# A change to a kernel

A Trainium2 kernel in Tile for eight cores. Each change is traced through the code before it is run; then its result is given, and at the end why.

## The inputs

From the reference program:

~~~python
D_MODEL = 1024
BATCH = 1
SEQ = 2048
DEPTH = 1
CHUNK = 64
Q_BLOCK = 2 * CHUNK
CONV_WIDTH = 31
D_CONV = D_MODEL // 2
SB_HEADS = 8
SB_HEAD_DIM = 64
D_SB = SB_HEADS * SB_HEAD_DIM
EPS = 1e-6
IN_SIZES = (2 * D_CONV, D_CONV, D_SB, D_SB, D_SB, D_SB, D_MODEL, D_MODEL)
D_IN = sum(IN_SIZES)
IN_SPLITS = tuple(int(i) for i in np.cumsum(IN_SIZES)[:-1])
kernel_name = "hybrid_conformer_conv_stickbreaking_gated"
_drawn_inputs = setup_float32
def setup_float32(seed: int = 0) -> dict:
    key = jax.random.key(0)
    ks = jax.random.split(key, 16)
    f32 = jnp.float32
    x = jax.random.normal(ks[0], (BATCH, SEQ, D_MODEL), f32)
    c = jax.random.normal(ks[1], (BATCH, D_MODEL), f32)
    w_ada = jax.random.normal(ks[2], (DEPTH, D_MODEL, 3 * D_MODEL), f32) * (0.1 * D_MODEL ** -0.5)
    b_small = 0.02 * jax.random.normal(ks[3], (DEPTH, 3 * D_MODEL), f32)
    b_ada = b_small + jnp.concatenate(
        [jnp.zeros((DEPTH, 2 * D_MODEL), f32), jnp.ones((DEPTH, D_MODEL), f32)], axis=-1)
    norm_g = 1.0 + 0.02 * jax.random.normal(ks[4], (DEPTH, D_MODEL), f32)
    w_in = jax.random.normal(ks[5], (DEPTH, D_MODEL, D_IN), f32) * D_MODEL ** -0.5
    q_gain = 1.0 + 0.02 * jax.random.normal(ks[6], (DEPTH, SB_HEAD_DIM), f32)
    k_gain = 1.0 + 0.02 * jax.random.normal(ks[7], (DEPTH, SB_HEAD_DIM), f32)
    w_dw = jax.random.normal(ks[8], (DEPTH, CONV_WIDTH, D_CONV), f32) * CONV_WIDTH ** -0.5
    b_dw = 0.02 * jax.random.normal(ks[9], (DEPTH, D_CONV), f32)
    ln_g = 1.0 + 0.02 * jax.random.normal(ks[10], (DEPTH, D_CONV), f32)
    ln_b = 0.02 * jax.random.normal(ks[11], (DEPTH, D_CONV), f32)
    w_conv_out = jax.random.normal(ks[12], (DEPTH, D_CONV, D_MODEL), f32) * D_CONV ** -0.5
    w_sb_out = jax.random.normal(ks[13], (DEPTH, D_SB, D_MODEL), f32) * D_SB ** -0.5
    w_out = jax.random.normal(ks[14], (DEPTH, D_MODEL, D_MODEL), f32) * D_MODEL ** -0.5
    return {"x": x, "c": c, "w_ada": w_ada, "b_ada": b_ada, "norm_g": norm_g, "w_in": w_in,
            "q_gain": q_gain, "k_gain": k_gain, "w_dw": w_dw, "b_dw": b_dw, "ln_g": ln_g,
            "ln_b": ln_b, "w_conv_out": w_conv_out, "w_sb_out": w_sb_out, "w_out": w_out}
def setup_float32(seed=0):
    import zlib
    import numpy as np
    out = dict(_drawn_inputs(seed))
    spreads = {}
    factors = {'norm_g': 6.537, 'q_gain': 8.0, 'k_gain': 8.0, 'b_dw': 7.866, 'ln_g': 8.0, 'ln_b': 8.0}
    for name, (base, spread) in spreads.items():
        noise = np.random.default_rng([zlib.crc32(name.encode()), seed]).standard_normal(out[name].shape)
        drawn = base * np.exp(spread * noise) if base else spread * noise
        out[name] = __import__('jax').numpy.asarray(drawn.astype(out[name].dtype))
    for name, factor in factors.items():
        out[name] = (out[name] * factor).astype(out[name].dtype)
    return out
def setup_inputs():
    return {k: jnp.asarray(v).astype(jnp.bfloat16) for k, v in setup_float32(0).items()}
~~~

## The kernel

This version passes the check below. Lines that stand in the diff are not repeated here, as marked.

~~~python
# ... lines 1 to 5 stand in the diff
BF = mybir.dt.bfloat16
# ... lines 7 to 12 stand in the diff
def input_shard_spec():
    cores = ("core_a", "core_b", "hbm")
    return {
        "w_ada": (None, None, cores),
        "b_ada": (None, cores),
    }
def _consts():
    eye = np.eye(128, dtype=np.float32)
# ... lines 21 to 106 stand in the diff
        DVE.tensor_mul(cact[:], csg[:], cc[:])
# ... lines 108 to 114 stand in the diff
            (sem,) = col.sems
            inc = col.remote_dma_broadcast_einops(
                mod24[:],
                modr[:].rearrange("o (j e) -> o j e", e=128),
                remote_sem=sem,
# ... lines 120 to 214 stand in the diff
                    PE.matmul(
                        vps[:, i, :],
                        lhsT=wqkv[:, k, 1024 + 128 * m : 1152 + 128 * m],
                        rhs=hrev(k),
# ... lines 219 to 256 stand in the diff
            for k in range(8):
                PE.matmul(
                    b_ps[:], lhsT=wglu[:, k, 512 + 128 * t : 640 + 128 * t], rhs=hT[:, k, :], start=k == 0, stop=k == 7
# ... lines 260 to 289 stand in the diff
                proj256(m_ps[:, i, :], wm, 256 * hp + 128 * i)
            ACT.activation(sm[:, 2 * hp : 2 * hp + 2, :], m_ps[:], ACTF.Sigmoid)
        uc = pl.tile([128, 4, 256], F32, name="uc")
        ucb = pl.tile([128, 4, 256], BF, name="ucb")
        def conv(t):
            c_ps = mm.tile([128, 2, 128], F32, name="c_ps", tag="mm")
            uv = u[:, t, :].rearrange("p (a c) -> p a c", a=2)
# ... lines 297 to 304 stand in the diff
            for t in range(4):
                PE.matmul(mean[:], lhsT=on512, rhs=ucb[:, t, :], start=t == 0, stop=t == 3)
            xsq = pl.tile([128, 4, 256], BF, name="xsq")
            for t in range(4):
                DVE.tensor_sub(uc[:, t, :], uc[:, t, :], mean[:])
                ACT.activation(xsq[:, t, :], uc[:, t, :], ACTF.Square)
            var = mm.tile([128, 256], F32, name="var", tag="mm")
# ... lines 312 to 320 stand in the diff
                ACT.activation(
                    sl[:], uc[:, t, :], ACTF.Sigmoid, scale=cols[:, 12 + t : 13 + t], bias=cols[:, 16 + t : 17 + t]
                )
                DVE.tensor_scalar(
                    uc[:, t, :], uc[:, t, :], cols[:, 12 + t : 13 + t], cols[:, 16 + t : 17 + t], op0=ALU.mult, op1=ALU.add
# ... lines 326 to 349 stand in the diff
                    j = 16 + 4 * q + i
                    PE.matmul(
                        g_ps[:, 128 * i : 128 * i + 128],
                        lhsT=ef[0:24, j : j + 1].broadcast_to([24, 128]),
                        rhs=mod24[:],
# ... lines 355 to 373 stand in the diff
            POOL.memset(s[:, 0:1], 1.0)
            for c in range(0, nb, 4):
                n = min(4, nb - c)
# ... lines 377 to 389 stand in the diff
            POOL.tensor_sub(w[:, 0:n0], s[:, 0:n0], s[:, 1 : 1 + n0])
            o_ps = op_.tile([128, 64], F32, name="o_ps", tag="o")
            for c in range(0, nb, 8):
                n = min(8, nb - c)
                tp = tpp.tile([128, 1024], BF, name="wt_ps", tag="tp")
                for i in range(n):
# ... lines 396 to 404 stand in the diff
                        o_ps[:],
                        lhsT=wt[:, 128 * i : 128 * i + 128],
                        rhs=vsb[:, T - b, :],
                        start=b == 0,
                        stop=b == nb - 1,
                    )
            ob = pl.tile([128, 64], BF, name="ob", tag="ob", bufs=2)
            DVE.tensor_copy(ob[:], o_ps[:])
            ot = op_.tile([64, 128], BF, name="ot", tag="o")
            PE.transpose(ot[:], ob[:], rev)
            DVE.tensor_copy(osend[T // 8][:, T % 8, :], ot[:])
        late = {}
        def open_late():
            t = pw.tile([128, 16384], BF, name="late", tag="slotm")
            late["fall"] = t[:, 0:8192].rearrange("p (r d) -> p r d", r=8)
            late["fin"] = [t[:, 8192:9216], t[:, 9216:10240]]
            late["orecv"] = [t[0:64, 10240 + 1024 * i : 11264 + 1024 * i].rearrange("p (r d) -> p r d", r=8) for i in range(2)]
# ... lines 422 to 435 stand in the diff
            for b in range(2):
                DVE.tensor_mul(og[64 * b : 64 * b + 64], orv[:, :, b, :], gv[:, :, b, ts_])
            yT = late["yT"][a]
            fin = late["fin"][a]
            fall = late["fall"]
            for q in range(2):
                y_ps = mm.tile([128, 4, 128], F32, name="yb_ps", tag="mm")
                for i in range(4):
                    c0 = 512 * q + 128 * i
                    for k in range(4):
                        PE.matmul(
                            y_ps[:, i, :], lhsT=wsb[:, k, c0 : c0 + 128], rhs=og[:, k, :], start=k == 0, stop=k == 3
                        )
                tmp = pl.tile([128, 4, 128], F32, name="ytmp", tag="ytmp", bufs=2)
                DVE.tensor_mul(tmp[:], y_ps[:], sm[:, 8 + 4 * q : 12 + 4 * q, ts_])
                DVE.tensor_add(yT[:, 4 * q : 4 * q + 4, :], tmp[:], yam[:, 4 * q : 4 * q + 4, ts_])
            for q in range(2):
                f_ps = mm.tile([128, 512], F32, name="f_ps", tag="mm")
                qs = slice(512 * q, 512 * q + 512)
                PE.matmul(f_ps[:], lhsT=eye, rhs=xt[:, a, qs], start=True, stop=False)
                for k in range(8):
                    PE.matmul(f_ps[:], lhsT=yT[:, k, :], rhs=wo[:, k, qs], start=False, stop=k == 7)
                if q == 0:
                    ACT.copy(fin[:, qs], f_ps[:])
                else:
# ... lines 461 to 511 stand in the diff
~~~

## The check

Each version is built for the chip and then run in the instruction-level simulator with its race detector on. The run must end, and the outputs must be finite and agree with the reference within bounds. A version can fail by a data race, a semaphore race, a deadlock, NaN or inf, wrong values, a read of memory that it has not written, or a refusal by the build. The simulator fills memory that was never written with NaN and refuses most reads of bytes that still belong to an earlier tile. Tile gives a tile its slot at its first write; tiles of one tag take their slots in the order in which the code first writes them, while other ready work may be reordered; a deadlock over slots is found when the kernel is built.

## Change 1, to the kernel above

~~~diff
--- before.py
+++ after.py
@@ -1,5 +1,6 @@
 import numpy as np
 import ml_dtypes
+from contextlib import ExitStack
 import concourse.bass as bass
 import concourse.tile as tile
 from concourse import mybir
@@ -7,6 +8,7 @@
 F32 = mybir.dt.float32
 ACTF = mybir.ActivationFunctionType
 ALU = mybir.AluOpType
+AX = mybir.AxisListType
 EPS = 1e-6
 NC = 8
 GROUPS = [list(range(NC))]
@@ -21,86 +23,67 @@
     rev = eye[::-1].copy()
     a = np.arange(128)
     mask = np.where(a[None, :] > a[:, None], 0.0, -30000.0).astype(np.float32)
-    bd = np.zeros((128, 128), np.float32)
-    bd[:64, :64] = 1.0 / 64
-    bd[64:, 64:] = 1.0 / 64
     ones = np.full((128, 128), 1.0 / 512, np.float32)
-    return np.concatenate([eye, rev, mask, bd, ones], axis=1).astype(ml_dtypes.bfloat16)
+    return np.concatenate([eye, rev, mask, ones], axis=1).astype(ml_dtypes.bfloat16)
 def kernel(tc, ins, outs):
     nc = tc.nc
     PE, ACT, DVE, POOL, SP = nc.tensor, nc.scalar, nc.vector, nc.gpsimd, nc.sync
     out = outs[0]
-    x = ins["x"][0].rearrange("(n h) d -> n h d", h=32)
+    x32 = ins["x"][0].rearrange("(n h) d -> n h d", h=32)
+    x128 = ins["x"][0].rearrange("(n h) d -> n h d", h=128)
     w_in = ins["w_in"][0].rearrange("(k p) n -> p k n", p=128)
     consts = nc.inline_tensor(_consts(), name="kconsts")
-    eyef = nc.inline_tensor(np.eye(128, dtype=np.float32), name="keyef")
+    eyef = nc.inline_tensor(np.eye(24, dtype=np.float32), name="keyef")
     flags = np.ones((NC, 128, 1), np.float32)
     flags[0] = 0.0
     flagt = nc.inline_tensor(flags, name="kflags")
-    pid = SP.partition_id()
-    from contextlib import ExitStack
-    es = ExitStack()
-    with es:
+    with ExitStack() as es:
         pw = es.enter_context(tc.sbuf_pool(name="pw", bufs=1))
         mm = es.enter_context(tc.psum_pool(name="mm", bufs=2))
-        xt = pw.tile([128, 2, 1024], BF, name="xt")
-        xh = pw.tile([64, 1024], BF, name="xh")
-        x128 = ins["x"][0].rearrange("(n h) d -> n h d", h=128)
-        SP.dma_start(out=xt[:, 0, :], in_=x128[bass.ds(pid, 1), :, :].rearrange("a p d -> (a p) d"))
-        SP.dma_start(out=xt[:, 1, :], in_=x128[bass.ds(pid + 8, 1), :, :].rearrange("a p d -> (a p) d"))
         early = tc.sbuf_pool(name="early", bufs=1)
         pe_ = early.__enter__()
+        cc = pe_.tile([128, 8], BF, name="cc")
+        ACT.dma_start(out=cc[:], in_=ins["c"][0].rearrange("(p k) -> p k", k=8))
         wada = pe_.tile([128, 8, 384], BF, name="wada")
-        SP.dma_start(out=wada[:], in_=ins["w_ada"][0].rearrange("(p k) n -> p k n", k=8))
-        cc = pe_.tile([128, 8], BF, name="cc")
-        POOL.dma_start(out=cc[:], in_=ins["c"][0].rearrange("(p k) -> p k", k=8))
+        wa = ins["w_ada"][0].rearrange("(p k) n -> p k n", k=8)
+        for h in range(2):
+            ACT.dma_start(out=wada[:, 4 * h : 4 * h + 4, :], in_=wa[:, 4 * h : 4 * h + 4, :])
         bada = pe_.tile([1, 384], BF, name="bada")
-        POOL.dma_start(out=bada[:], in_=ins["b_ada"][:, :])
-        SP.dma_start(
-            out=xh[0:32, :], in_=x[bass.ds((pid * 4 + 63) % 64, 1), :, :].rearrange("a p d -> (a p) d")
-        )
-        SP.dma_start(out=xh[32:64, :], in_=x[bass.ds(pid * 4 + 31, 1), :, :].rearrange("a p d -> (a p) d"))
-        kc = pw.tile([128, 640], BF, name="kc")
-        POOL.dma_start(out=kc[:], in_=consts[:, :])
+        ACT.dma_start(out=bada[:], in_=ins["b_ada"][:, :])
+        kc = pw.tile([128, 512], BF, name="kc")
+        ACT.dma_start(out=kc[:], in_=consts[:, :])
         eye = kc[:, 0:128]
         rev = kc[:, 128:256]
         maskb = kc[:, 256:384]
-        bd64 = kc[:, 384:512]
-        on512 = kc[:, 512:640]
-        ef = pw.tile([128, 128], F32, name="ef")
+        on512 = kc[:, 384:512]
+        pid = SP.partition_id()
+        xt = pw.tile([128, 2, 1024], BF, name="xt")
+        xh = pe_.tile([64, 1024], BF, name="xh")
+        SP.dma_start(out=xt[:, 0, :], in_=x128[bass.ds(pid, 1), :, :].rearrange("a p d -> (a p) d"))
+        SP.dma_start(out=xt[:, 1, :], in_=x128[bass.ds(pid + 8, 1), :, :].rearrange("a p d -> (a p) d"))
+        rows = pe_.tile([22, 128], BF, name="rows")
+        ef = pw.tile([24, 24], F32, name="ef")
+        POOL.dma_start(out=rows[0:8, :], in_=ins["norm_g"][0].rearrange("(a b) -> a b", b=128))
         POOL.dma_start(out=ef[:], in_=eyef[:, :])
-        flag = pw.tile([128, 1], F32, name="flag")
-        SP.dma_start(out=flag[:], in_=flagt[bass.ds(pid, 1), :, :].rearrange("a p d -> (a p) d"))
-        rows = pe_.tile([22, 128], BF, name="rows")
-        POOL.dma_start(out=rows[0:8, :], in_=ins["norm_g"][0].rearrange("(a b) -> a b", b=128))
+        POOL.dma_start(out=rows[20:21, 0:64], in_=ins["q_gain"][:, :])
+        POOL.dma_start(out=rows[21:22, 0:64], in_=ins["k_gain"][:, :])
+        POOL.dma_start(out=rows[20:21, 64:128], in_=ins["q_gain"][:, :])
+        POOL.dma_start(out=rows[21:22, 64:128], in_=ins["k_gain"][:, :])
         POOL.dma_start(out=rows[8:12, :], in_=ins["b_dw"][0].rearrange("(a b) -> a b", b=128))
         POOL.dma_start(out=rows[12:16, :], in_=ins["ln_g"][0].rearrange("(a b) -> a b", b=128))
-        POOL.dma_start(out=rows[16:20, :], in_=ins["ln_b"][0].rearrange("(a b) -> a b", b=128))
-        POOL.dma_start(out=rows[20:21, 0:64], in_=ins["q_gain"][:, :])
-        POOL.dma_start(out=rows[20:21, 64:128], in_=ins["q_gain"][:, :])
-        POOL.dma_start(out=rows[21:22, 0:64], in_=ins["k_gain"][:, :])
-        POOL.dma_start(out=rows[21:22, 64:128], in_=ins["k_gain"][:, :])
         wdwr = pe_.tile([31, 512], BF, name="wdwr")
-        POOL.dma_start(out=wdwr[:], in_=ins["w_dw"][0])
-        wqkv = pe_.tile([128, 8, 1536], BF, name="wqkv")
-        for k in range(8):
-            SP.dma_start(out=wqkv[:, k, :], in_=w_in[:, k, 1536:3072])
-        wglu = pw.tile([128, 8, 1024], BF, name="wglu", tag="slotg")
-        for k in range(0, 8, 2):
-            SP.dma_start(out=wglu[:, k : k + 2, :], in_=w_in[:, k : k + 2, 0:1024])
-        wga = pw.tile([128, 8, 512], BF, name="wga")
-        SP.dma_start(out=wga[:], in_=w_in[:, :, 1024:1536])
-        wgb = pw.tile([128, 8, 512], BF, name="wgb")
-        SP.dma_start(out=wgb[:], in_=w_in[:, :, 3072:3584])
-        wm = pw.tile([128, 8, 2048], BF, name="wm", tag="slotm")
-        for k in range(8):
-            SP.dma_start(out=wm[:, k, :], in_=w_in[:, k, 3584:5632])
-        wco = pw.tile([128, 4, 1024], BF, name="wco")
-        SP.dma_start(out=wco[:], in_=ins["w_conv_out"][0].rearrange("(k p) n -> p k n", p=128))
-        wsb = pw.tile([128, 4, 1024], BF, name="wsb")
-        SP.dma_start(out=wsb[:], in_=ins["w_sb_out"][0].rearrange("(k p) n -> p k n", p=128))
+        ACT.dma_start(out=rows[16:20, :], in_=ins["ln_b"][0].rearrange("(a b) -> a b", b=128))
+        ACT.dma_start(out=wdwr[:], in_=ins["w_dw"][0])
+        wqkv = pw.tile([128, 8, 1536], BF, name="wqkv", tag="slotm")
+        modr = pe_.tile([1, 384], F32, name="modr")
+        for k in range(2):
+            SP.dma_start(out=wqkv[:, k, 0:1024], in_=w_in[:, k, 1536:2560])
         p1 = tc.psum_pool(name="p1", bufs=1)
         pp = p1.__enter__()
+        epst = pw.tile([128, 1], F32, name="epst")
+        DVE.memset(epst[:], EPS)
+        zero = pw.tile([128, 1], F32, name="zero")
+        DVE.memset(zero[:], 0.0)
         csg = pe_.tile([128, 8], F32, name="csg")
         ACT.activation(csg[:], cc[:], ACTF.Sigmoid)
         cact = pe_.tile([128, 8], BF, name="cact")
@@ -108,7 +91,6 @@
         mod_ps = mm.tile([1, 384], F32, name="mod_ps", tag="mm")
         for k in range(8):
             PE.matmul(mod_ps[:], lhsT=cact[:, k : k + 1], rhs=wada[:, k, :], start=k == 0, stop=k == 7)
-        modr = pe_.tile([1, 384], F32, name="modr")
         DVE.tensor_add(modr[:], mod_ps[:], bada[:])
         mod24 = pw.tile([24, 128], F32, name="mod24")
         with tc.collective(replica_groups=GROUPS, shared_outs=[mod24[:]], sems=1) as col:
@@ -120,95 +102,127 @@
                 repeat="R o j e -> S (R j o) e",
             )
             col.wait_inc(sem, inc, acquire=[mod24[:]])
+        DVE.tensor_copy(
+            wqkv[0:1, 2:8, 0:1].rearrange("p k o -> p (k o)"), modr[0:1, 0:6]
+        )
+        for k in range(2, 8):
+            SP.dma_start(out=wqkv[:, k, 0:1024], in_=w_in[:, k, 1536:2560])
+        SP.dma_start(
+            out=xh[0:32, :], in_=x32[bass.ds((pid * 4 + 63) % 64, 1), :, :].rearrange("a p d -> (a p) d")
+        )
+        SP.dma_start(out=xh[32:64, :], in_=x32[bass.ds(pid * 4 + 31, 1), :, :].rearrange("a p d -> (a p) d"))
+        flag = pw.tile([128, 1], F32, name="flag")
+        SP.dma_start(out=flag[:], in_=flagt[bass.ds(pid, 1), :, :].rearrange("a p d -> (a p) d"))
+        for k in range(0, 8, 2):
+            SP.dma_start(out=wqkv[:, k : k + 2, 1024:1536], in_=w_in[:, k : k + 2, 2560:3072])
+        wglu = pw.tile([128, 8, 1024], BF, name="wglu", tag="slotg")
+        for k in range(8):
+            SP.dma_start(out=wglu[:, k, :], in_=w_in[:, k, 0:1024])
+        wga = pw.tile([128, 8, 512], BF, name="wga")
+        for k in range(0, 8, 2):
+            SP.dma_start(out=wga[:, k : k + 2, :], in_=w_in[:, k : k + 2, 1024:1536])
+        sq = pe_.tile([128, 1024], F32, name="sq")
+        ss = pe_.tile([128, 3], F32, name="ss")
+        DVE.memset(ss[:], 1024.0)
+        rs0 = pe_.tile([128, 3], F32, name="rs0")
+        rs = pe_.tile([128, 3], F32, name="rs")
+        dhi = pe_.tile([128, 3, 128], BF, name="dhi")
+        dlo = pe_.tile([128, 3, 128], BF, name="dlo")
+        def scale_diag(a):
+            ACT.activation(rs0[:, a : a + 1], ss[:, a : a + 1], ACTF.Sqrt, scale=1.0 / 1024, bias=epst[:])
+            DVE.reciprocal(rs[:, a : a + 1], rs0[:, a : a + 1])
+            DVE.tensor_scalar(dhi[:, a, :], eye, rs[:, a : a + 1], None, op0=ALU.mult)
+            DVE.scalar_tensor_tensor(
+                dlo[:, a, :], eye, rs[:, a : a + 1], dhi[:, a, :], op0=ALU.mult, op1=ALU.subtract
+            )
+        for a in range(2):
+            ACT.activation(sq[:], xt[:, a, :], ACTF.Square, accum_out=ss[:, a : a + 1])
+        for a in range(2):
+            scale_diag(a)
+        hT = pw.tile([128, 8, 320], BF, name="hT")
+        xps = []
+        for q in range(4):
+            xp = pp.tile([128, 2, 256], F32, name="xp", tag="x", bufs=4)
+            xps.append(xp)
+            for i in range(2):
+                j = 2 * q + i
+                for a in range(2):
+                    o_ = xp[:, i, 128 * a : 128 * a + 128]
+                    lw = xt[:, a, 128 * j : 128 * j + 128]
+                    PE.matmul(o_, lhsT=lw, rhs=dhi[:, a, :], start=True, stop=False)
+                    PE.matmul(o_, lhsT=lw, rhs=dlo[:, a, :], start=False, stop=True)
         rps = mm.tile([128, 22], BF, name="rps", tag="mm")
         PE.transpose(rps[:], rows[:], eye[0:22, 0:22])
         cols = pw.tile([128, 22], F32, name="cols")
         DVE.tensor_copy(cols[:], rps[:])
-        dps = mm.tile([128, 4, 32], BF, name="dps", tag="mm")
-        for t in range(4):
-            PE.transpose(dps[:, t, 0:31], wdwr[:, 128 * t : 128 * t + 128], eye[0:31, 0:31])
-        wdwT = pw.tile([128, 4, 31], F32, name="wdwT")
-        DVE.tensor_copy(wdwT[:], dps[:, :, 0:31])
         gain = pw.tile([128, 1], F32, name="gain")
         DVE.tensor_scalar(gain[:], cols[:, 20:21], cols[:, 21:22], 0.125, op0=ALU.mult, op1=ALU.mult)
-        sq = pe_.tile([128, 1024], F32, name="sq")
-        ss = pe_.tile([128, 3], F32, name="ss")
-        DVE.memset(ss[:], 1.0)
-        ACT.activation(sq[:], xt[:, 0, :], ACTF.Square, accum_out=ss[:, 0:1])
-        ACT.activation(sq[:], xt[:, 1, :], ACTF.Square, accum_out=ss[:, 1:2])
-        ACT.activation(sq[0:64, :], xh[:], ACTF.Square, accum_out=ss[0:64, 2:3])
-        ms = pe_.tile([128, 3], F32, name="ms")
-        DVE.tensor_scalar(ms[:], ss[:], 1.0 / 1024, EPS, op0=ALU.mult, op1=ALU.add)
-        rs0 = pe_.tile([128, 3], F32, name="rs0")
-        ACT.activation(rs0[:], ms[:], ACTF.Ln)
-        rs = pe_.tile([128, 3], F32, name="rs")
-        ACT.activation(rs[:], rs0[:], ACTF.Exp, scale=-0.5)
-        xn = pe_.tile([128, 3, 1024], BF, name="xn")
-        DVE.tensor_scalar(xn[0:64, 2, :], xh[:], rs[0:64, 2:3], None, op0=ALU.mult)
-        for a in range(2):
-            DVE.tensor_scalar(xn[:, a, :], xt[:, a, :], rs[:, a : a + 1], None, op0=ALU.mult)
-        hT = pw.tile([128, 8, 320], BF, name="hT")
-        tps = []
-        for q in range(3):
-            tp = pp.tile([128, 3, 320], BF, name=f"tp{q}")
-            tps.append(tp)
-        for j in range(8):
-            tp = tps[j // 3][:, j % 3, :]
-            js = slice(128 * j, 128 * j + 128)
-            for a in range(2):
-                PE.transpose(tp[:, 128 * a : 128 * a + 128], xn[:, a, js], eye)
-            PE.transpose(tp[:, 256:320], xn[0:64, 2, js], eye[0:64, 0:64])
         mps = mm.tile([128, 24], F32, name="mps", tag="mm")
-        PE.transpose(mps[:], mod24[:], ef[0:24, 0:24])
+        PE.transpose(mps[:], mod24[:], ef[:])
         gs = pw.tile([128, 8], F32, name="gs")
         shf = pw.tile([128, 8], F32, name="shf")
+        DVE.scalar_tensor_tensor(gs[:], mps[:, 8:16], 1.0, cols[:, 0:8], op0=ALU.add, op1=ALU.mult)
         DVE.tensor_copy(shf[:], mps[:, 0:8])
-        DVE.scalar_tensor_tensor(gs[:], mps[:, 8:16], 1.0, cols[:, 0:8], op0=ALU.add, op1=ALU.mult)
+        def modulate(eng, o_, i_, j):
+            if eng is DVE:
+                DVE.tensor_scalar(o_, i_, gs[:, j : j + 1], shf[:, j : j + 1], op0=ALU.mult, op1=ALU.add)
+            else:
+                ACT.activation(o_, i_, ACTF.Identity, bias=shf[:, j : j + 1], scale=gs[:, j : j + 1])
         for j in range(8):
-            tp = tps[j // 3][:, j % 3, :]
-            main_o = hT[:, j, :].rearrange("p (a c) -> p a c", a=2)
-            eng = DVE if j % 2 == 0 else ACT
-            for o_, i_ in (
-                (main_o[:, :, 32:160], tp[:, 0:256].rearrange("p (a c) -> p a c", a=2)),
-                (main_o[:, :, 0:32], tp[:, 256:320].rearrange("p (a c) -> p a c", a=2)),
-            ):
-                if eng is DVE:
-                    DVE.tensor_scalar(o_, i_, gs[:, j : j + 1], shf[:, j : j + 1], op0=ALU.mult, op1=ALU.add)
-                else:
-                    ACT.activation(o_, i_, ACTF.Identity, bias=shf[:, j : j + 1], scale=gs[:, j : j + 1])
+            main_o = hT[:, j, :].rearrange("p (a c) -> p a c", a=2)[:, :, 32:160]
+            modulate(
+                (DVE, ACT)[j % 2], main_o, xps[j // 2][:, j % 2, :].rearrange("p (a c) -> p a c", a=2), j
+            )
         def hrev(j):
             return hT[:, j, :].rearrange("p (a c) -> p a c", a=2)[:, :, 159:31:-1]
+        def hone(j, a):
+            return hT[:, j, 160 * a + 32 : 160 * a + 160]
         def hfwd(j):
             return hT[:, j, :].rearrange("p (a c) -> p a c", a=2)[:, :, 32:160]
-        snd = pe_.tile([64, 8, 6, 128], BF, name="snd")
-        epst = pw.tile([128, 1], F32, name="epst")
-        DVE.memset(epst[:], EPS)
-        zero = pw.tile([128, 1], F32, name="zero")
-        DVE.memset(zero[:], 0.0)
-        for hp in range(4):
-            qk = pp.tile([128, 2, 256], F32, name="qk", tag="qk", bufs=2)
+        snd = pe_.tile([64, 8, 4, 128], BF, name="snd")
+        sndv = pe_.tile([64, 8, 2, 128], BF, name="sndv")
+        for a in range(2):
             for i in range(2):
+                qk = pp.tile([128, 512], F32, name="qk", tag="x", bufs=4)
                 for k in range(8):
-                    lw = wqkv[:, k, 512 * i + 128 * hp : 512 * i + 128 * hp + 128]
-                    PE.matmul(qk[:, i, :], lhsT=lw, rhs=hrev(k), start=k == 0, stop=k == 7)
-            sqk = pe_.tile([128, 512], BF, name="sqk", tag="sqk", bufs=2)
-            ACT.activation(sqk[:], qk[:].rearrange("p a b -> p (a b)"), ACTF.Square)
-            sps = pp.tile([128, 512], F32, name="sps", tag="sps", bufs=1)
-            PE.matmul(sps[:], lhsT=bd64, rhs=sqk[:], start=True, stop=True)
-            y0 = pe_.tile([128, 512], F32, name="y0", tag="y0", bufs=2)
-            ACT.activation(y0[:], sps[:], ACTF.Ln, bias=epst[:])
-            y1 = pe_.tile([128, 512], F32, name="y1", tag="y1", bufs=2)
-            ACT.activation(y1[:], y0[:], ACTF.Exp, scale=-0.5)
-            y1v = y1[:].rearrange("p (a b) -> p a b", a=2)
-            sv = snd[:, 2 * hp : 2 * hp + 2, :, :].rearrange("p h c t -> p h (c t)")
-            for e in range(2):
-                es_ = slice(64 * e, 64 * e + 64)
-                DVE.scalar_tensor_tensor(
-                    sv[:, e, 0:256], qk[es_, 0, :], gain[es_, :], y1v[es_, 0, :], op0=ALU.mult, op1=ALU.mult
-                )
-                DVE.tensor_mul(sv[:, e, 256:512], qk[es_, 1, :], y1v[es_, 1, :])
+                    PE.matmul(
+                        qk[:], lhsT=hone(k, a), rhs=wqkv[:, k, 512 * i : 512 * i + 512], start=k == 0, stop=k == 7
+                    )
+                qk3 = qk[:].rearrange("p (h d) -> p h d", d=64)
+                sqk = pe_.tile([128, 512], F32, name="sqk", tag="sqk", bufs=2)
+                ACT.activation(sqk[:], qk[:], ACTF.Square)
+                s8 = pe_.tile([128, 8], F32, name="s8", tag="s8", bufs=2)
+                DVE.tensor_reduce(s8[:], sqk[:].rearrange("p (h d) -> p h d", d=64), axis=AX.X, op=ALU.add)
+                r8 = pe_.tile([128, 8], F32, name="r8", tag="r8", bufs=2)
+                ACT.activation(r8[:], s8[:], ACTF.Sqrt, scale=1.0 / 64, bias=epst[:])
+                i8 = pe_.tile([128, 8], F32, name="i8", tag="i8", bufs=2)
+                DVE.reciprocal(i8[:], r8[:])
+                qn = pe_.tile([128, 8, 64], BF, name="qn", tag="qn", bufs=2)
+                DVE.tensor_mul(qn[:], qk3, i8[:].unsqueeze(2).broadcast_to([128, 8, 64]))
+                tq = pp.tile([128, 4, 128], BF, name="tq", tag="t", bufs=2)
+                for hp in range(4):
+                    PE.transpose(
+                        tq[:, hp, :], qn[:, 2 * hp : 2 * hp + 2, :].rearrange("p h d -> p (h d)"), rev
+                    )
+                sv = snd[:, :, 2 * i + a, :].rearrange("p (m b) t -> p m b t", b=2)
+                if i == 0:
+                    DVE.tensor_scalar(sv[:, :, 0, :], tq[0:64], gain[0:64, :], None, op0=ALU.mult)
+                    ACT.activation(sv[:, :, 1, :], tq[64:128], ACTF.Copy, scale=gain[64:128, :])
+                else:
+                    DVE.tensor_copy(sv[:, :, 0, :], tq[0:64])
+                    ACT.copy(sv[:, :, 1, :], tq[64:128])
+        rcv = pw.tile([64, 8, 4, 128], BF, name="rcv")
+        rcvv = pw.tile([64, 8, 2, 128], BF, name="rcvv")
+        def exchange(dst, src):
+            with tc.collective(replica_groups=GROUPS, shared_outs=[dst], sems=1) as col:
+                (sem,) = col.sems
+                inc = col.remote_dma_broadcast_einops(dst, src, remote_sem=sem, rearrange="R p S f -> S p R f")
+                col.wait_inc(sem, inc, acquire=[dst])
+        exchange(
+            rcv[:].rearrange("p r c t -> p r (c t)"), snd[:].rearrange("p r c t -> p r (c t)")
+        )
         for hp in range(2):
-            vps = pp.tile([128, 2, 256], F32, name="vps", tag="qk", bufs=2)
+            vps = mm.tile([128, 2, 256], F32, name="vps", tag="mm")
             for i in range(2):
                 m = 2 * hp + i
                 for k in range(8):
@@ -219,38 +233,61 @@
                         start=k == 0,
                         stop=k == 7,
                     )
-            sv = snd[:, 4 * hp : 4 * hp + 4, :, :].rearrange("p (m a) c t -> p m a (c t)", a=2)
-            DVE.tensor_copy(sv[:, :, 0, 512:768], vps[0:64])
-            ACT.copy(sv[:, :, 1, 512:768], vps[64:128])
-        rcv = pw.tile([64, 8, 6, 128], BF, name="rcv")
-        with tc.collective(replica_groups=GROUPS, shared_outs=[rcv[:]], sems=1) as col:
-            (sem,) = col.sems
-            inc = col.remote_dma_broadcast_einops(
-                rcv[:].rearrange("p r c t -> p r (c t)"),
-                snd[:].rearrange("p r c t -> p r (c t)"),
-                remote_sem=sem,
-                rearrange="R p S f -> S p R f",
-            )
-            col.wait_inc(sem, inc, acquire=[rcv[:]])
+            sv = sndv[:, 4 * hp : 4 * hp + 4, :, :].rearrange("p (m a) c t -> p m a (c t)", a=2)
+            DVE.tensor_copy(sv[:, :, 0, :], vps[0:64])
+            ACT.copy(sv[:, :, 1, :], vps[64:128])
+        exchange(
+            rcvv[:].rearrange("p r c t -> p r (c t)"), sndv[:].rearrange("p r c t -> p r (c t)")
+        )
+        wgb = pw.tile([128, 8, 512], BF, name="wgb")
+        DVE.tensor_copy(wgb[0:1, 0:8, 0:1].rearrange("p k o -> p (k o)"), sndv[0:1, 0, 0, 0:8])
+        for k in range(0, 8, 2):
+            SP.dma_start(out=wgb[:, k : k + 2, :], in_=w_in[:, k : k + 2, 3072:3584])
+        wm = pw.tile([128, 8, 2048], BF, name="wm", tag="slotm")
+        for k in range(8):
+            SP.dma_start(out=wm[:, k, :], in_=w_in[:, k, 3584:5632])
+        wco = pw.tile([128, 4, 1024], BF, name="wco")
+        SP.dma_start(out=wco[:], in_=ins["w_conv_out"][0].rearrange("(k p) n -> p k n", p=128))
+        wsb = pw.tile([128, 4, 1024], BF, name="wsb")
+        SP.dma_start(out=wsb[:], in_=ins["w_sb_out"][0].rearrange("(k p) n -> p k n", p=128))
+        ACT.activation(sq[0:64, :], xh[:], ACTF.Square, accum_out=ss[0:64, 2:3])
+        scale_diag(2)
+        hps = pp.tile([128, 8, 64], F32, name="hps", tag="x", bufs=4)
+        for j in range(8):
+            lw = xh[:, 128 * j : 128 * j + 128]
+            PE.matmul(hps[:, j, :], lhsT=lw, rhs=dhi[0:64, 2, 0:64], start=True, stop=False)
+            PE.matmul(hps[:, j, :], lhsT=lw, rhs=dlo[0:64, 2, 0:64], start=False, stop=True)
+        for j in range(8):
+            halo_o = hT[:, j, :].rearrange("p (a c) -> p a c", a=2)[:, :, 0:32]
+            modulate((DVE, ACT)[j % 2], halo_o, hps[:, j, :].rearrange("p (a c) -> p a c", a=2), j)
+        dps = pp.tile([128, 4, 32], BF, name="dps", tag="t", bufs=2)
+        for t in range(4):
+            PE.transpose(dps[:, t, 0:31], wdwr[:, 128 * t : 128 * t + 128], eye[0:31, 0:31])
+        wdwT = pw.tile([128, 4, 31], F32, name="wdwT")
+        DVE.tensor_copy(wdwT[:], dps[:, :, 0:31])
+        wdwB = pw.tile([128, 4, 31], BF, name="wdwB")
+        DVE.tensor_copy(wdwB[:], dps[:, :, 0:31])
         p1.__exit__(None, None, None)
         early.__exit__(None, None, None)
         pl = es.enter_context(tc.sbuf_pool(name="pl", bufs=1))
         zp = es.enter_context(tc.psum_pool(name="zp", bufs=3))
         tpp = es.enter_context(tc.psum_pool(name="tpp", bufs=2))
         op_ = es.enter_context(tc.psum_pool(name="op", bufs=1))
-        u = pl.tile([128, 4, 320], BF, name="u")
-        ga = pl.tile([128, 4, 256], BF, name="ga")
-        gb = pl.tile([64, 8, 256], BF, name="gb")
-        sm = pl.tile([128, 16, 256], BF, name="sm")
+        u = pw.tile([128, 4, 320], BF, name="u")
+        ga = pw.tile([128, 4, 256], BF, name="ga")
+        gb = pw.tile([64, 8, 256], BF, name="gb")
+        sm = pw.tile([128, 16, 256], BF, name="sm")
+        yam = pw.tile([128, 8, 256], BF, name="yam")
         vsb = pl.tile([128, 16, 64], BF, name="vsb")
-        yam = pl.tile([128, 8, 256], BF, name="yam")
         diags = {}
-        def build_diag(t):
+        def build_diag(t, eng):
             d = pl.tile([128, 31, 128], BF, name="diag", tag="diag", bufs=2)
             diags[t] = d
-            for j in range(31):
-                e = DVE if t < 2 else POOL
-                e.tensor_scalar(d[:, j, :], eye, wdwT[:, t, j : j + 1], None, op0=ALU.mult)
+            eng.tensor_mul(
+                d[:],
+                eye.unsqueeze(1).broadcast_to([128, 31, 128]),
+                wdwB[:, t, :].unsqueeze(2).broadcast_to([128, 31, 128]),
+            )
         def glu(t):
             a_ps = mm.tile([128, 320], F32, name="a_ps", tag="mm")
             b_ps = mm.tile([128, 320], F32, name="b_ps", tag="mm")
@@ -260,30 +297,28 @@
                 )
             for k in range(8):
                 PE.matmul(a_ps[:], lhsT=wglu[:, k, 128 * t : 128 * t + 128], rhs=hT[:, k, :], start=k == 0, stop=k == 7)
-            sg = pl.tile([128, 320], F32, name="sg", tag="sg", bufs=2)
+            sg = pw.tile([128, 320], F32, name="sg", tag="sg", bufs=1)
             ACT.activation(sg[:], b_ps[:], ACTF.Sigmoid)
             DVE.tensor_mul(u[:, t, :], a_ps[:], sg[:])
             DVE.tensor_scalar(u[:, t, 0:32], u[:, t, 0:32], flag[:], None, op0=ALU.mult)
         def proj256(ps, w, c0):
             for k in range(8):
                 PE.matmul(ps, lhsT=w[:, k, c0 : c0 + 128], rhs=hfwd(k), start=k == 0, stop=k == 7)
-        def gates():
-            for hp in range(2):
-                g_ps = mm.tile([128, 2, 256], F32, name="g_ps", tag="mm")
-                for i in range(2):
-                    proj256(g_ps[:, i, :], wga, 256 * hp + 128 * i)
-                sg = pl.tile([128, 2, 256], F32, name="sgg", tag="sgg", bufs=2)
-                ACT.activation(sg[:], g_ps[:], ACTF.Sigmoid)
-                DVE.tensor_mul(ga[:, 2 * hp : 2 * hp + 2, :], g_ps[:], sg[:])
-            for hp in range(2):
-                g_ps = mm.tile([128, 2, 256], F32, name="g_ps", tag="mm")
-                for i in range(2):
-                    proj256(g_ps[:, i, :], wgb, 256 * hp + 128 * i)
-                sg = pl.tile([128, 2, 256], F32, name="sgg", tag="sgg", bufs=2)
-                ACT.activation(sg[:], g_ps[:], ACTF.Sigmoid)
-                gv = gb[:, 4 * hp : 4 * hp + 4, :].rearrange("p (m a) t -> p m a t", a=2)
-                DVE.tensor_mul(gv[:, :, 0, :], g_ps[0:64], sg[0:64])
-                DVE.tensor_mul(gv[:, :, 1, :], g_ps[64:128], sg[64:128])
+        def gate(w, hp):
+            g_ps = mm.tile([128, 2, 256], F32, name="g_ps", tag="mm")
+            for i in range(2):
+                proj256(g_ps[:, i, :], w, 256 * hp + 128 * i)
+            sg = pw.tile([128, 2, 256], F32, name="sgg", tag="sgg", bufs=1)
+            ACT.activation(sg[:], g_ps[:], ACTF.Sigmoid)
+            return g_ps, sg
+        def gate_a(hp):
+            g_ps, sg = gate(wga, hp)
+            DVE.tensor_mul(ga[:, 2 * hp : 2 * hp + 2, :], g_ps[:], sg[:])
+        def gate_b(hp):
+            g_ps, sg = gate(wgb, hp)
+            gv = gb[:, 4 * hp : 4 * hp + 4, :].rearrange("p (m a) t -> p m a t", a=2)
+            DVE.tensor_mul(gv[:, :, 0, :], g_ps[0:64], sg[0:64])
+            DVE.tensor_mul(gv[:, :, 1, :], g_ps[64:128], sg[64:128])
         def mgate(hp):
             m_ps = mm.tile([128, 2, 256], F32, name="m_ps", tag="mm")
             for i in range(2):
@@ -297,8 +332,19 @@
             for j in range(31):
                 PE.matmul(c_ps[:], lhsT=diags[t][:, j, :], rhs=uv[:, :, j + 2 : j + 130], start=j == 0, stop=j == 30)
             cv = c_ps[:].rearrange("p a c -> p (a c)")
-            DVE.tensor_scalar(uc[:, t, :], cv, cols[:, 8 + t : 9 + t], None, op0=ALU.add)
-            ACT.activation(ucb[:, t, :], cv, ACTF.Identity, bias=cols[:, 8 + t : 9 + t])
+            ACT.activation(uc[:, t, :], cv, ACTF.Identity, bias=cols[:, 8 + t : 9 + t])
+            ACT.activation(ucb[:, t, :], uc[:, t, :], ACTF.Copy)
+        def conv_dve(t, j0, j1):
+            uv = u[:, t, :].rearrange("p (a c) -> p a c", a=2)
+            ucv = uc[:, t, :].rearrange("p (a c) -> p a c", a=2)
+            for j in range(j0, j1):
+                src = uv[:, :, j + 2 : j + 130]
+                if j == 0:
+                    DVE.tensor_scalar(ucv, src, wdwT[:, t, 0:1], cols[:, 8 + t : 9 + t], op0=ALU.mult, op1=ALU.add)
+                else:
+                    DVE.scalar_tensor_tensor(ucv, src, wdwT[:, t, j : j + 1], ucv, op0=ALU.mult, op1=ALU.add)
+            if j1 == 31:
+                ACT.activation(ucb[:, t, :], uc[:, t, :], ACTF.Copy)
         u3 = pl.tile([128, 4, 256], BF, name="u3")
         def lnorm():
             mean = mm.tile([128, 256], F32, name="mean", tag="mm")
@@ -312,9 +358,9 @@
             for t in range(4):
                 PE.matmul(var[:], lhsT=on512, rhs=xsq[:, t, :], start=t == 0, stop=t == 3)
             r0 = pl.tile([128, 256], F32, name="r0")
-            ACT.activation(r0[:], var[:], ACTF.Ln, bias=epst[:])
+            ACT.activation(r0[:], var[:], ACTF.Sqrt, bias=epst[:])
             r1 = pl.tile([128, 256], F32, name="r1")
-            ACT.activation(r1[:], r0[:], ACTF.Exp, scale=-0.5)
+            DVE.reciprocal(r1[:], r0[:])
             for t in range(4):
                 DVE.tensor_mul(uc[:, t, :], uc[:, t, :], r1[:])
                 sl = pl.tile([128, 256], F32, name="sl", tag="sl", bufs=2)
@@ -326,24 +372,24 @@
                 )
                 DVE.tensor_mul(sl[:], sl[:], ga[:, t, :])
                 DVE.tensor_mul(u3[:, t, :], uc[:, t, :], sl[:])
-        def ya():
-            for cp in range(4):
-                y_ps = mm.tile([128, 2, 256], F32, name="y_ps", tag="mm")
-                for i in range(2):
-                    c0 = 256 * cp + 128 * i
-                    for k in range(4):
-                        PE.matmul(
-                            y_ps[:, i, :], lhsT=wco[:, k, c0 : c0 + 128], rhs=u3[:, k, :], start=k == 0, stop=k == 3
-                        )
-                DVE.tensor_mul(yam[:, 2 * cp : 2 * cp + 2, :], y_ps[:], sm[:, 2 * cp : 2 * cp + 2, :])
-        wo = pw.tile([128, 8, 1024], BF, name="wo", tag="slotg")
-        for k in range(0, 8, 2):
-            SP.dma_start(
-                out=wo[:, k : k + 2, :],
-                in_=ins["w_out"][0].rearrange("(k p) n -> p k n", p=128)[:, k : k + 2, :],
-            )
+        def ya(cp):
+            y_ps = mm.tile([128, 2, 256], F32, name="y_ps", tag="mm")
+            for i in range(2):
+                c0 = 256 * cp + 128 * i
+                for k in range(4):
+                    PE.matmul(y_ps[:, i, :], lhsT=wco[:, k, c0 : c0 + 128], rhs=u3[:, k, :], start=k == 0, stop=k == 3)
+            DVE.tensor_mul(yam[:, 2 * cp : 2 * cp + 2, :], y_ps[:], sm[:, 2 * cp : 2 * cp + 2, :])
+        wo_ = {}
+        def load_wo():
+            wo = pw.tile([128, 8, 1024], BF, name="wo", tag="slotg")
+            wo_[0] = wo
+            for k in range(0, 8, 2):
+                SP.dma_start(
+                    out=wo[:, k : k + 2, :],
+                    in_=ins["w_out"][0].rearrange("(k p) n -> p k n", p=128)[:, k : k + 2, :],
+                )
         gbc = pl.tile([128, 1024], F32, name="gbc")
-        def gate_wout():
+        def gate_bc():
             for q in range(2):
                 g_ps = mm.tile([128, 512], F32, name="gb_ps", tag="mm")
                 for i in range(4):
@@ -355,19 +401,21 @@
                         start=True,
                         stop=True,
                     )
-                DVE.tensor_copy(gbc[:, 512 * q : 512 * q + 512], g_ps[:])
-            for k in range(8):
-                POOL.tensor_mul(wo[:, k, :], wo[:, k, :], gbc[:])
+                ACT.copy(gbc[:, 512 * q : 512 * q + 512], g_ps[:])
+        def gate_wout(k0, k1):
+            for k in range(k0, k1):
+                POOL.tensor_mul(wo_[0][:, k, :], wo_[0][:, k, :], gbc[:])
         def kcol(t):
             return rcv[:, t % 8, 2 + t // 8, :]
         def vtrans():
             v_ps = tpp.tile([128, 16, 64], BF, name="v_ps", tag="tp")
             for t in range(16):
-                PE.transpose(v_ps[:, t, :], rcv[:, t % 8, 4 + t // 8, :], eye[0:64, 0:64])
+                PE.transpose(v_ps[:, t, :], rcvv[:, t % 8, t // 8, :], eye[0:64, 0:64])
             DVE.tensor_copy(vsb[:], v_ps[:])
         osend = [pl.tile([64, 8, 128], BF, name=f"os{i}") for i in range(2)]
         def qtile(T):
             nb = T + 1
+            n0 = 128 * nb
             s = pl.tile([128, 2049], F32, name="s", tag="s", bufs=2)
             w = pl.tile([128, 2048], BF, name="w", tag="w", bufs=2)
             qv = rcv[:, T % 8, T // 8, :]
@@ -377,13 +425,10 @@
                 z = zp.tile([128, 512], F32, name="z", tag="z")
                 for i in range(n):
                     b = c + i
-                    PE.matmul(
-                        z[:, 128 * i : 128 * i + 128], lhsT=qv, rhs=kcol(T - b), start=True, stop=b != 0
-                    )
+                    PE.matmul(z[:, 128 * i : 128 * i + 128], lhsT=qv, rhs=kcol(T - b), start=True, stop=b != 0)
                     if b == 0:
                         PE.matmul(z[:, 0:128], lhsT=eye, rhs=maskb, start=False, stop=True)
                 ACT.activation(s[:, 1 + 128 * c : 1 + 128 * (c + n)], z[:, 0 : 128 * n], ACTF.Sigmoid, scale=-1.0)
-            n0 = 128 * nb
             DVE.tensor_tensor_scan(
                 s[:, 1 : 1 + n0], s[:, 1 : 1 + n0], zero[:].broadcast_to([128, n0]), 1.0, op0=ALU.mult, op1=ALU.max
             )
@@ -396,9 +441,9 @@
                     PE.transpose(tp[:, 128 * i : 128 * i + 128], w[:, 128 * (c + i) : 128 * (c + i) + 128], eye)
                 wt = pl.tile([128, 1024], BF, name="wt", tag="wt", bufs=2)
                 if (c // 8) % 2 == 0:
+                    ACT.copy(wt[:, 0 : 128 * n], tp[:, 0 : 128 * n])
+                else:
                     DVE.tensor_copy(wt[:, 0 : 128 * n], tp[:, 0 : 128 * n])
-                else:
-                    ACT.copy(wt[:, 0 : 128 * n], tp[:, 0 : 128 * n])
                 for i in range(n):
                     b = c + i
                     PE.matmul(
@@ -422,14 +467,10 @@
             late["yT"] = [t[:, 12288 + 1024 * i : 13312 + 1024 * i].rearrange("p (r d) -> p r d", r=8) for i in range(2)]
             late["og"] = [t[:, 14336 + 512 * i : 14848 + 512 * i].rearrange("p (r d) -> p r d", r=4) for i in range(2)]
         def send_o(a):
-            with tc.collective(replica_groups=GROUPS, shared_outs=[late["orecv"][a]], sems=1) as col:
-                (sem,) = col.sems
-                inc = col.remote_dma_broadcast_einops(
-                    late["orecv"][a], osend[a][:], remote_sem=sem, rearrange="R p S f -> S p R f"
-                )
-                col.wait_inc(sem, inc, acquire=[late["orecv"][a]])
+            exchange(late["orecv"][a], osend[a][:])
         def final(a):
             ts_ = slice(128 * a, 128 * a + 128)
+            wo = wo_[0]
             og = late["og"][a]
             orv = late["orecv"][a].rearrange("p (m b) t -> p m b t", b=2)
             gv = gb[:].rearrange("p (m b) t -> p m b t", b=2)
@@ -461,51 +502,67 @@
                     DVE.tensor_copy(fin[:, qs], f_ps[:])
             with tc.collective(replica_groups=GROUPS, shared_outs=[fall], sems=1) as col:
                 (sem,) = col.sems
-                inc = col.remote_dma_broadcast_einops(
-                    fall, fin, remote_sem=sem, repeat="R p f -> S p R f"
-                )
+                inc = col.remote_dma_broadcast_einops(fall, fin, remote_sem=sem, repeat="R p f -> S p R f")
                 col.wait_inc(sem, inc, acquire=[fall])
             for r in range(0, 8, 4):
                 SP.dma_start(
                     out=out[0, 1024 * a + 128 * r : 1024 * a + 128 * r + 512, :].rearrange("(r p) d -> p r d", p=128),
                     in_=fall[:, r : r + 4, :],
                 )
-        build_diag(0)
-        build_diag(1)
+        build_diag(0, DVE)
+        build_diag(1, POOL)
         glu(0)
         glu(1)
         vtrans()
-        qtile(0)
+        qtile(15)
         glu(2)
-        qtile(1)
         glu(3)
-        qtile(2)
-        gates()
-        for T in range(3, 8):
-            qtile(T)
-            mgate(T - 3)
+        qtile(14)
+        gate_a(0)
+        gate_a(1)
+        load_wo()
+        conv_dve(3, 0, 8)
+        qtile(13)
         conv(0)
+        conv_dve(3, 8, 16)
+        qtile(12)
+        conv(1)
+        build_diag(2, DVE)
+        conv_dve(3, 16, 24)
+        qtile(11)
+        gate_b(0)
+        gate_b(1)
+        conv_dve(3, 24, 31)
+        conv(2)
+        qtile(10)
+        gate_bc()
+        lnorm()
+        mgate(0)
+        mgate(1)
+        qtile(9)
+        mgate(2)
+        mgate(3)
+        qtile(8)
+        mgate(4)
         mgate(5)
+        qtile(7)
         mgate(6)
         mgate(7)
         open_late()
-        build_diag(2)
+        qtile(6)
+        send_o(1)
+        gate_wout(0, 4)
+        ya(0)
+        ya(1)
+        qtile(5)
+        gate_wout(4, 8)
+        ya(2)
+        ya(3)
+        qtile(4)
+        qtile(3)
+        qtile(2)
+        qtile(1)
+        qtile(0)
         send_o(0)
-        gate_wout()
-        qtile(8)
-        conv(1)
-        build_diag(3)
-        qtile(9)
-        qtile(10)
-        conv(2)
-        qtile(11)
-        conv(3)
-        lnorm()
-        qtile(12)
-        ya()
-        qtile(13)
+        final(1)
         final(0)
-        qtile(14)
-        qtile(15)
-        send_o(1)
-        final(1)
~~~

### Trace

1. Hunks in order.
- Header: `AX`, `ExitStack` import.
- Constants: `bd` block dropped, `kc` 640→512 columns, `eyef`/`ef` 24×24.
- Loads: moved between queues; `xh` into the early pool; `wqkv` into `pw`, tag `slotm`; `ef`, `epst`, `zero`, `modr` moved.
- After the first collective: DVE writes one column of `wqkv[0:1, 2:8]`, then DMAs cover it.
- Norm: `dhi`, `dlo`, `xps` (PSUM tag `x`, 4 banks) replace `xn` and its transposes.
- q/k: token-major `qk` (tag `x`), `tq` (tag `t`, 2 banks); `snd` has 4 channels, `sndv` 2; `exchange` is called twice.
- Late loads of `wgb`, `wm`; halo part `hps`; `wdwB`.
- `u`, `ga`, `gb`, `sm`, `yam`, `sg`, `sgg` go to `pw`.
- `build_diag` as one multiply; `conv_dve`; Sqrt plus reciprocal; `ya(cp)`, `load_wo`, `gate_bc`, split `gate_wout`; new schedule, T from 15 down.

2. Constants. Concatenating four 128-wide blocks gives 512; `on512 = kc[:, 384:512]` is the fourth, `ones`. The only `bd64` reader was removed. `ef[0:24, j : j + 1]` has j = 16+4q+i, at most 23, inside 24 columns. `PE.transpose(mps[:], mod24[:], ef[:])` needs 24×24.

3. Gating writes. `DVE.tensor_copy(wqkv[0:1, 2:8, 0:1]..., modr[0:1, 0:6])` puts 6 values in slots k=2..7. The later `SP.dma_start(out=wqkv[:, k, 0:1024]...)` overwrite the same bytes, so Tile orders them (WAW), and PE reads after the DMA. `modr` comes from `mod_ps` and `bada`, loaded on ACT and independent of SP, so no cycle. The `wgb` copy reads `sndv[0:1, 0, 0, 0:8]`, 8 values, written by the `vps` copies; DMAs then cover all 8 k. Is `"p k o -> p (k o)"` legal with k stepping 1536 or 512? o has size one, so the result is a single strided dim; whether the builder folds it is not printed. A residual refusal risk.

4. Norm. `DVE.memset(ss[:], 1024.0)`, then `accum_out=ss[:, a : a + 1]`. Would the seed be added? The Trainium skill on activation tables says the accumulator output sums results in the engine's own accumulator, which is then written out; a memory seed is not described as an input. Seed rows 64..127 of column 2 stay 1024, so Sqrt(1+eps) there is finite. `scale_diag(2)` therefore reads only written bytes. `dhi+dlo` holds rs to about 16 bits; lhsT `xt[:, a, 128j..]` with a diagonal rhs gives x transposed and scaled per token. Halo: K=64, `dhi[0:64, 2, 0:64]`, matching `xh` with 64 rows.

5. `xp` bank: four groups of two matmuls, `start=True` on `dhi`, then `dlo`. Could the i=1 start clear bits before i=0's `dlo` lands? The Trainium skill on PSUM says a second start in the bank would make an open group overwrite. In code order each `dlo` directly follows its `dhi`; Tile keeps TensorE pairs on a bank in queue order, and matmuls complete in program order. The hazard is closed.

6. PSUM count: `mm` 2 + `x` 4 + `t` 2 = 8 banks. `qk` trips: the first needs an `xp` slot, freed by `modulate`, which needs `gs`, `shf`, `cols` from `rps` and `mps` in `mm`, not in `x`. No cycle. Fifth in the q/k sequence, `hps` follows a released `qk`. After `p1` exits: 2 + 3 + 2 + 1 = 8.

7. q/k values. `hone(k, a)` is [128,128]; `qk` is tokens × 512. `s8` sums 64 dims per head; Sqrt(s/64+eps), reciprocal, broadcast over 64. Transpose with `rev` reverses tokens, matching `hrev` for v. `tq[:, hp, :]` rows are heads 2hp (0..63) and 2hp+1 (64..127); `sv[:, :, 0, :]` is [64,4,128]. The last trip, i=1, a=1, writes channel 3. `kcol` reads 2+t//8 in {2,3}; `qv` reads 0 or 1. `gain` is applied to q at 0:64 and 64:128, both filled by the duplicated gain loads. q is rounded twice to bf16, while the squares are now fp32: a modest trade.
The operand `ACTF.Copy, scale=gain[64:128, :]` is a [64,1] per-partition scale on ACT; the skill on ScalarE takes scale as an immediate or pointer. PSUM bf16 reads are legal for ACT and DVE.

8. Exchanges. `rcv` is [64,8,4,128] from `snd`; `rcvv` [64,8,2,128] from `sndv`. `vtrans` reads `rcvv[:, t % 8, t // 8, :]`, t=0..15, all written. `exchange` waits with `acquire=[dst]` on its own semaphore, and all cores run the same order.

9. Slots. `slotm`: `wqkv` (24 KiB), `wm` (32 KiB), `late` (32 KiB). `wm` DMAs follow the `vps` matmuls; `late` is first written by `send_o(1)`, after `mgate(7)`. `slotg`: `wo` follows `glu(3)`. `diag` has 2 slots: `build_diag(2, DVE)` follows `conv(0)` in code, which frees diagonal 0. Releases all depend on earlier work.

10. Space. `pw` bytes: 4096+1024+32768+512+16384+8192+5120+8192+4096+3·8192 = 104960; moved tiles 20992, `sg`/`sgg` 3328, small ones about 1300: near 130600. `pl`: 10240+15872+6144+8192+24592+4096+256+4096 = 73488. Total about 204100 against about 212,800, more than 5 KiB clear. The early pool, about 36 KB, is smaller than `pl`.

11. `conv_dve(3)`: ranges 0–8, 8–16, 16–24, 24–31 cover all 31 taps, offset j+2 as in `conv`; bias at j=0. The in-place operand has an identical pattern. `ucb` is written only at j1=31. `conv(0..2)` and these precede `lnorm`; `gate_a` precedes it too. `wdwB` is exact, since `w_dw` is bf16. `build_diag(1, POOL)` touches only SBUF.

12. Tail. `send_o(1)` follows `qtile(8)`, so T=8..15 have filled `osend[1]`; `send_o(0)` follows `qtile(0)`. `ya(0..3)` read `sm` groups 0..7 from `mgate(0..3)` and `u3`; `final` reads `sm` 8..15 from `mgate(4..7)`, `gb` from `gate_b`, and `wo` after both `gate_wout` halves. The two finals share `fall`; the second collective lists it in `shared_outs`, after the first one's output DMAs.

13. Weighing. No fault was followed to a failure. The riskiest new access is the column written into `wqkv` ahead of its DMA, closed by the DMAs that rewrite those bytes. Residual risk is refusal of the size-one merge and the `ss` seed. The forecast is that it should pass.

Verdict before the run: it passes the check (chance of passing: 77 in 100).

### Result

The version passed the check.

## Why change 1 passed

A near version read memory that it had not written, or went out of bounds:

~~~text
concourse.bass_interp.WorkerFailure: Worker process crashed during simulation: 1 (exit code 1), 2 (exit code 1), 3 (exit code 1), 4 (exit code 1), 5 (exit code 1), 6 (exit code 1), 7 (exit code 1), 8 (exit code 1)
Worker 1 raised RuntimeError: Attempt to read data for sbuf tensor vsb_496 (id: 71) accessed memory that's potentially conflicting with
- wada_105 (line 47, id: 7)
(The other workers' errors are in this exception's `raised`, and on stderr.)
~~~

From that version to this one:

~~~diff
--- before.py
+++ after.py
@@ -514,7 +514,7 @@
         glu(0)
         glu(1)
+        vtrans()
         qtile(15)
         glu(2)
-        vtrans()
         glu(3)
         qtile(14)
~~~

The order of writer and first reader of `vsb` is all that differs between the two versions. `vsb` has one printed writer, `DVE.tensor_copy(vsb[:], v_ps[:])` in `vtrans()`. Every `qtile(T)` reads it through `rhs=vsb[:, T - b, :]`; with T=15 the loop takes b=0..15, so all 16 blocks are read. Here `vtrans()` stands after `glu(1)` and before `qtile(15)`, so Tile has a write to order those matmuls after.

In the near version `vtrans()` stood after `glu(2)`, hence after `qtile(15)`. At that point the matmuls read a tile that no earlier instruction had written. The message matches: a read of `vsb_496` met bytes "potentially conflicting with" `wada_105`. `wada` is in the `early` pool, closed before `pl`, which holds `vsb`, is opened. The message names tensors, not the instruction, but only `qtile` reads `vsb`, and `qtile(15)` is the only call of it that stands before `vtrans()` in the near version.

The deciding rule, from the message and the stated check, is that, for most reads, a tile must be written, in code order, before its first read. Dependencies follow the traced accesses, so a later write cannot supply an earlier read. The kernel before the change was protected likewise: `vtrans()` preceded its first tile, `qtile(0)`.

On a chip. No chip run of this version is shown, and a pass in the simulator leaves that open.

The trace in hindsight. The forecast was right, but no step decided the real risk. Step 8 checks what `vtrans` reads ("t=0..15, all written"), and no step asks whether `vsb` is written before `qtile(15)`. Step 13 names a different spot, "the column written into `wqkv` ahead of its DMA".

Step 10: "24592" for the `s` and `w` slots is false: with slots padded to 32 bytes they take 2·8224 + 2·4096 = 24640, so the listed sum "73488" becomes 73536. The margin is unaffected.

The pass settles, for the build and simulator, step 3's doubt over the size-one merge and step 4's doubt over the `ss` seed. Step 3 left that merge open as not printed.

To carry over. When a change reorders calls that share a tile, list for each tile the call that writes it and the first call that now reads it, and check that the writer comes first in code order.
